# A change to a kernel

A Trainium2 kernel in Tile for eight cores. Each change is traced through the code before it is run; then its result is given, and at the end why.

## The inputs

From the reference program:

~~~python
D_MODEL = 1024
BATCH = 1
SEQ = 1024
DEPTH = 2
N_META = 16
D_CONV = 512
CONV_A_WIDTH = 3
DN_HEADS = 4
DN_HEAD_DIM = 128
DN_DIM = DN_HEADS * DN_HEAD_DIM
DN_CONV_WIDTH = 4
DN_CHUNK = 64
D_MIX = D_CONV + DN_DIM
IN_DIM = 3 * D_CONV + 4 * DN_DIM + 2 * DN_HEADS
SWA_HEADS = 16
SWA_KV_HEADS = 4
SWA_HEAD_DIM = 64
SWA_WINDOW = 128
SWA_BLOCK = 128
D_FF = 2816
FFN_CONV_WIDTH = 3
EPS = 1e-6
N_EVEN = (DEPTH + 1) // 2
N_ODD = DEPTH // 2
kernel_name = "hybrid_shortconv_gdn_swa_convffn_meta"
_drawn_inputs = setup_float32
def setup_float32(seed: int = 0) -> dict:
    key = jax.random.key(0)
    ks = jax.random.split(key, 24)
    nrm = lambda k, s, scale: jax.random.normal(k, s, jnp.float32) * scale
    gain = lambda k, s: 1.0 + 0.05 * jax.random.normal(k, s, jnp.float32)
    dt = jnp.exp(jax.random.uniform(ks[7], (N_EVEN, DN_HEADS), jnp.float32, np.log(1e-3), np.log(1e-1)))
    return {
        "x": nrm(ks[0], (BATCH, SEQ, D_MODEL), 1.0),
        "meta_tokens": nrm(ks[1], (N_META, D_MODEL), 1.0),
        "attn_norm_w": gain(ks[2], (DEPTH, D_MODEL)),
        "ffn_norm_w": gain(ks[3], (DEPTH, D_MODEL)),
        "mix_w_in": nrm(ks[4], (N_EVEN, D_MODEL, IN_DIM), D_MODEL ** -0.5),
        "conv_a_w": nrm(ks[5], (N_EVEN, CONV_A_WIDTH, D_CONV), CONV_A_WIDTH ** -0.5),
        "dn_conv_w": nrm(ks[6], (N_EVEN, DN_CONV_WIDTH, 3 * DN_DIM), DN_CONV_WIDTH ** -0.5),
        "dn_a_log": jnp.log(jax.random.uniform(ks[8], (N_EVEN, DN_HEADS), jnp.float32, 1.0, 16.0)),
        "dn_dt_bias": dt + jnp.log(-jnp.expm1(-dt)),
        "dn_norm_w": gain(ks[9], (N_EVEN, DN_HEAD_DIM)),
        "mix_w_out": nrm(ks[10], (N_EVEN, D_MIX, D_MODEL), D_MIX ** -0.5),
        "swa_wq": nrm(ks[11], (N_ODD, D_MODEL, SWA_HEADS * SWA_HEAD_DIM), D_MODEL ** -0.5),
        "swa_wk": nrm(ks[12], (N_ODD, D_MODEL, SWA_KV_HEADS * SWA_HEAD_DIM), D_MODEL ** -0.5),
        "swa_wv": nrm(ks[13], (N_ODD, D_MODEL, SWA_KV_HEADS * SWA_HEAD_DIM), D_MODEL ** -0.5),
        "swa_q_norm_w": gain(ks[14], (N_ODD, SWA_HEAD_DIM)),
        "swa_k_norm_w": gain(ks[15], (N_ODD, SWA_HEAD_DIM)),
        "swa_sinks": nrm(ks[16], (N_ODD, SWA_HEADS), 0.5),
        "swa_wo": nrm(ks[17], (N_ODD, SWA_HEADS * SWA_HEAD_DIM, D_MODEL), (SWA_HEADS * SWA_HEAD_DIM) ** -0.5),
        "ffn_w_up": nrm(ks[18], (DEPTH, D_MODEL, 2 * D_FF), D_MODEL ** -0.5),
        "ffn_conv_w": nrm(ks[19], (DEPTH, FFN_CONV_WIDTH, D_FF), FFN_CONV_WIDTH ** -0.5),
        "ffn_w_down": nrm(ks[20], (DEPTH, D_FF, D_MODEL), D_FF ** -0.5),
    }
def setup_float32(seed=0):
    import zlib
    import numpy as np
    out = dict(_drawn_inputs(seed))
    spreads = {}
    factors = {'swa_q_norm_w': 8.0, 'swa_k_norm_w': 8.0, 'swa_sinks': 8.0}
    for name, (base, spread) in spreads.items():
        noise = np.random.default_rng([zlib.crc32(name.encode()), seed]).standard_normal(out[name].shape)
        drawn = base * np.exp(spread * noise) if base else spread * noise
        out[name] = __import__('jax').numpy.asarray(drawn.astype(out[name].dtype))
    for name, factor in factors.items():
        out[name] = (out[name] * factor).astype(out[name].dtype)
    return out
def setup_inputs():
    return {k: jnp.asarray(v).astype(jnp.bfloat16) for k, v in setup_float32(0).items()}
~~~

## The kernel

This version passes the check below. Parts that the changes do not touch are left out, as marked.

~~~python
import numpy as np
import ml_dtypes
from concourse import mybir, bass
from concourse.libnrt import PhysicalAddress, get_dma_mask_from_physical, logical_to_physical_core_id
from concourse.kernels.custom_comms.operand import DstId, remote_transfer
BF = mybir.dt.bfloat16
F16 = mybir.dt.float16
F32 = mybir.dt.float32
AF = mybir.ActivationFunctionType
OP = mybir.AluOpType
GROUPS = [list(range(8))]
EPS = 1e-6
T = 520
C = 104
NCH = 5
HALO0 = 10
W0 = T + HALO0
HF = 8
EXT = 144
KW = 247
CAXES = ("core_b", "hbm")
NEG = -1e30
TW = (312, 208)
TO = (0, 312)
def input_shard_spec():
    return {
        "conv_a_w": (None, None, CAXES),
        "dn_a_log": (None, CAXES),
        "dn_dt_bias": (None, CAXES),
        "mix_w_out": (None, None, CAXES),
        "swa_wq": (None, None, CAXES),
        "swa_wk": (None, None, CAXES),
        "swa_wv": (None, None, CAXES),
        "swa_sinks": (None, CAXES),
        "swa_wo": (None, None, CAXES),
        "ffn_conv_w": (None, None, CAXES),
        "ffn_w_down": (None, CAXES, None),
    }
def _tables():
    bf = ml_dtypes.bfloat16
    ident = np.eye(128, dtype=bf)
    j = np.arange(C)[:, None]
    i = np.arange(C)[None, :]
    incl = (j <= i).astype(bf)
    strict = (j < i).astype(bf)
    lv = []
    for b in (1, 2, 4, 8, 16, 32, 64):
        lv.append(((i // (2 * b) == j // (2 * b)) & ((i // b) % 2 == 1) & ((j // b) % 2 == 0)).astype(bf))
    cm = np.zeros((128, 9, C), dtype=bf)
    for n, m in enumerate([incl, strict] + lv):
        cm[:C, n] = m
    triu = np.zeros((128, 2, C), dtype=np.float32)
    triu[:C, 0] = (j <= i)
    triu[:C, 1] = np.eye(C)
    blk = np.zeros((128, 128), dtype=bf)
    blk[:64, :64] = 1
    blk[64:, 64:] = 1
    consts = np.concatenate([ident, blk, np.ones((128, 128), bf), cm.reshape(128, -1)], axis=1)
    am = np.full((8, C, NCH, KW), NEG, dtype=np.float32)
    for r in range(8):
        s = r // 4
        for t in range(NCH):
            q = T * s + C * t + np.arange(C)[:, None]
            kk = T * s + C * t - 127 + np.arange(231)[None, :]
            ok = (kk >= 16) & (q - kk >= 0) & (q - kk < 128)
            am[r, :, t, :231][ok] = 0.0
            mk = np.arange(16)[None, :]
            okm = mk <= q
            am[r, :, t, 231:][okm] = 0.0
    am = am.astype(bf).reshape(8 * C, NCH * KW)
    sm = np.zeros((8, 128, 2), dtype=np.float32)
    sm[4:, :, 0] = 1.0
    sm[:4, :, 1] = 1.0
    sel = np.zeros((8, 8, 2, 128), dtype=np.float32)
    for r in range(8):
        for q in range(8):
            sel[r, q, int(q // 4 != r // 4)] = 1.0
    return consts, triu, am, sm.reshape(8 * 128, 2), sel.reshape(64, 256)
def _send(tc, cc, sem, plan):
    for arm in tc.SwitchCoreId([mybir.EngineType.Pool], n=512):
        base = arm.logical - arm.logical % 8
        me = arm.logical % 8
        taken = 0
        trs = []
        todo = plan(me)
        order = sorted(range(len(todo)), key=lambda q: (todo[q][0] // 4 == me // 4))
        for q in order:
            dr, ne, src, dst = todo[q]
            pd = logical_to_physical_core_id((base + dr) % 128, arm.node_id_4 & 1, trn_type="TRN2")
            free = get_dma_mask_from_physical(arm.pa.phys, pd) & ~taken
            es = [e for e in range(16) if free >> e & 1][:ne]
            assert len(es) == ne, (me, dr, hex(free))
            m = sum(1 << e for e in es)
            taken |= m
            pa = PhysicalAddress.from_phys(pd)
            trs.append(remote_transfer(dst_ids=[DstId(rid=pa.rid, pnc=pa.pnc)], dma_engine_mask=m,
                                       remote_sem=sem.sem, src=src, dst=dst))
        if trs:
            cc.remote_dma_fused(trs)
def kernel(tc, ins, outs):
    nc = tc.nc
    consts_np, triu_np, am_np, sm_np, sel_np = _tables()
    d_const = nc.inline_tensor(consts_np, name="k_const")
    d_triu = nc.inline_tensor(triu_np.reshape(128, -1), name="k_triu")
    d_am = nc.inline_tensor(am_np, name="k_am")
    d_sm = nc.inline_tensor(sm_np, name="k_sm")
    d_sel = nc.inline_tensor(sel_np, name="k_sel")
    pid = nc.sync.partition_id()
    cc_ = pid % 4
    ss_ = pid // 4
    with tc.sbuf_pool(name="sb", bufs=1) as sb, tc.psum_pool(name="pp", bufs=1) as pp:
        stack = [sb]
        opened = {}
        def push(name):
            cm_ = tc.sbuf_pool(name=name, bufs=1, reuse_waits="tile")
            opened[name] = cm_
            stack.append(cm_.__enter__())
        def pop(name):
            stack.pop()
            opened[name].__exit__(None, None, None)
        def st(name, shape, dt=F16, **kw):
            return stack[-1].tile(shape, dt, name=name, **kw)
        def P2(name="p2"):
            return pp.tile([128, 2, 512], F32, name=name, tag="p2", bufs=3)
        def P1(name="p1", dt=F32):
            return pp.tile([128, 512 if dt == F32 else 1024], dt, name=name, tag="p1", bufs=2)
        rS = st("rS", [128, 128])
        rBig = st("rBig", [128, 22 * T], BF)
        rYa = rBig[:, 0:4 * T].rearrange("p (c t) -> p c t", c=4)
        rYp = [rBig[:, 4 * T:4 * T + 4 * TW[0]].bitcast(F16).rearrange("p (c t) -> p c t", c=4),
               rBig[:, 4 * T + 4 * TW[0]:8 * T].bitcast(F16).rearrange("p (c t) -> p c t", c=4)]
        rR0 = rBig[:, 8 * T:14 * T].rearrange("p (j m t) -> p j m t", j=3, m=2)
        o1 = 14 * T + 8 * TW[0]
        rOp = [rBig[:, 14 * T:o1].bitcast(F16).rearrange("p (c i t) -> p c i t", c=4, i=2),
               rBig[:, o1:22 * T].bitcast(F16).rearrange("p (c i t) -> p c i t", c=4, i=2)]
        rF = rBig[0:C, 0:8 * NCH * 256].rearrange("p (r n f) -> p r n f", r=8, n=NCH)
        hx = [st(f"hx{n}", [128, 2, 4, T]) for n in range(2)]
        hx.append(hx[0])
        hq = [st(f"hq{n}", [8, T], F32) for n in range(3)]
        hext_n = [HF, EXT, HF]
        he = [st(f"he{n}", [128, 4, 2, hext_n[n]]) for n in range(3)]
        rR1 = st("rR1", [128, 3, 2, T], BF)
        rR = [rR0, rR1[:]]
        res = st("res", [128, 2, T], F32)
        id16 = st("id16", [128, 128])
        con = st("con", [128, 3 * 128 + 9 * C], BF)
        tri = st("tri", [128, 2, C], F32)
        sm = st("sm", [128, 2], F32)
        NR = 70
        pr = st("pr", [NR, 128], BF)
        pr2 = st("pr2", [NR, 128], BF)
        nc.gpsimd.memset(pr2[:], 0.0)
        prm = st("prm", [128, NR], F32)
        gsc = st("gsc", [C, 2], BF)
        snk = st("snk", [C, 4], BF)
        wout = st("wout", [128, 4, 2, 256], BF)
        wup = [st("wup0", [128, 8, 2, 704], BF), None]
        wdn = [st("wdn0", [128, 6, 4, 256], BF), None]
        sel = st("sel", [8, 2, 128], F32)
        mhalf = st("mhalf", [128, 1], F32)
        nc.gpsimd.memset(mhalf[:], -0.5)
        epc = st("epc", [128, 2], F32)
        nc.gpsimd.memset(epc[:, 0:1], EPS)
        nc.gpsimd.memset(epc[:, 1:2], 4 * EPS)
        push("pA0")
        hnT = st("hnT", [128, 8, W0])
        win = st("win", [128, 8, 7, 128], BF)
        wba = st("wba", [128, 8, 2], BF)
        dgc = st("dgc", [128, 15, 128], BF)
        xr = st("xr", [106, 5, 256], BF)
        fAr = st("fAr", [26, 256], BF)
        fBr = st("fBr", [26, 256], BF)
        nc.gpsimd.memset(fAr[:], 0.0)
        push("pA1")
        x = ins["x"][0]
        meta = ins["meta_tokens"]
        dma = nc.sync.dma_start
        xt = st("xt", [106, 5, 1024], BF)
        fA = st("fA", [26, 1024], BF)
        fB = st("fB", [26, 1024], BF)
        nc.vector.memset(fA[:], 0.0)
        xc = bass.ds(cc_ * 256, 256)
        dma(out=xt[:, 1, :], in_=x[bass.ds(ss_ * 520 + 80, 106), :])
        dma(out=xt[:, 2, :], in_=x[bass.ds(ss_ * 520 + 186, 106), :])
# ... lines 185 to 195 left out
        def load_win(g):
            dma(out=win[:, :, g, :], in_=wiv[:, :, g, bass.ds(cc_ * 128, 128)])
# ... lines 198 to 231 left out
        for l in range(2):
            for tp in range(3):
                r0 = 32 + 18 * l + 6 * tp
                sd(out=pr2[r0:r0 + 5, :], in_=ins["ffn_conv_w"][l, tp, 0:640].rearrange("(k p) -> k p", p=128))
                sd(out=pr2[r0 + 5:r0 + 6, 0:64], in_=ins["ffn_conv_w"][l, tp:tp + 1, 640:704])
        sd(out=snk[:], in_=ins["swa_sinks"][0:1, :].broadcast_to([C, 4]))
        def load_ffn(l):
            v = ins["ffn_w_up"][l].rearrange("(k p) (g f) -> p k g f", p=128, g=2)
            for k in range(8):
                dma(out=wup[l][:, k], in_=v[:, k, :, bass.ds(cc_ * 704, 704)])
            for q in range(4):
                col = ((pid + (1 + q)) % 4) * 256
                dma(out=wdn[l][:, 0:5, q, :],
                    in_=ins["ffn_w_down"][l, 0:640, bass.ds(col, 256)].rearrange("(k p) d -> p k d", p=128))
                dma(out=wdn[l][0:64, 5, q, :], in_=ins["ffn_w_down"][l, 640:704, bass.ds(col, 256)])
        load_ffn(0)
        with tc.collective(
            replica_groups=GROUPS,
            shared_outs=[rS[:], rBig[:], rR1[:]] + [t[:] for t in hx[:2] + hq + he],
            sems=24,
        ) as cc:
            sems = list(cc.sems)
            def ag(src, dst_of, n_eng=4):
                return lambda r: [(4 * (r // 4) + j, n_eng, src, dst_of(r % 4)) for j in range(4)]
            V, A, PE, G = nc.vector, nc.scalar, nc.tensor, nc.gpsimd
            def rsq(o, i, scale, eps):
                e = {EPS: 0, 4 * EPS: 1}[eps]
                A.activation(o, i, AF.Sqrt, scale=scale, bias=epc[0:o.shape[0], e:e + 1])
                V.reciprocal(o, o)
            V.tensor_scalar(out=fB[:], in0=fB[:], scalar1=sm[0:26, 0:1], scalar2=None, op0=OP.mult)
            V.scalar_tensor_tensor(out=xt[0:26, 0, :], in0=fA[:], scalar=sm[0:26, 1:2], in1=fB[:], op0=OP.mult, op1=OP.add)
            V.tensor_copy(id16[:], ident)
            ptp = P1("ptp", BF)
            PE.transpose(ptp[:, 0:8], pr[0:8, :], ident[0:8, 0:8])
            V.tensor_copy(prm[:, 0:8], ptp[:, 0:8])
            ssq0 = st("ssq0", [106, 5], F32)
            junk = st("junk", [128, 1024])
            rs0 = st("rs0", [106, 5], F32)
            xn = st("xn", [106, 5, 1024])
            for t in (1, 2, 3, 4, 0):
                A.activation(junk[0:106, :], xt[:, t, :], AF.Square, accum_out=ssq0[:, t:t + 1])
                V.tensor_scalar(out=rs0[:, t:t + 1], in0=ssq0[:, t:t + 1], scalar1=1.0 / 1024, scalar2=EPS, op0=OP.mult, op1=OP.add)
# ... lines 274 to 283 left out
            def proj(g):
                p = P2(f"pj{g}")
                for hf in range(2):
                    for k in range(8):
                        PE.matmul(p[:, hf, 0:265], lhsT=win[:, k, g, :], rhs=hnT[:, k, 265 * hf:265 * hf + 265],
                                  start=(k == 0), stop=(k == 7))
                return p
# ... lines 291 to 296 left out
            def conv(src, q0, taps):
                p = P2("pcv")
                for hf in range(2):
                    for tp in range(taps):
                        o = HALO0 - (taps - 1) + tp + 260 * hf
                        PE.matmul(p[:, hf, 0:260], lhsT=dgc[:, q0 + tp, :], rhs=src[:, o:o + 260],
                                  start=(tp == 0), stop=(tp == taps - 1))
                return p
            def v2(ap):
                return ap.rearrange("p (a b) -> p a b", a=2)
            def silu2(p, name, dt=F16):
                th = st(name + "_th", [128, T], F32, tag="th", bufs=2)
                A.activation(v2(th[:]), p[:, :, 0:260], AF.Tanh, scale=0.5)
                y = st(name, [128, T], dt)
                V.scalar_tensor_tensor(out=v2(y[:]), in0=v2(th[:]), scalar=1.0, in1=p[:, :, 0:260], op0=OP.add, op1=OP.mult)
                return y
# ... lines 313 to 339 left out
            SL = [(n // 3, n % 3) for n in range(NCH)]
            BK = [(0, 0, 3), (1, 3, 2)]
            def slot(p, n, w=C, rows=128):
                b, q = SL[n]
                return p[0:rows, b, w * q:w * q + w]
            def bank(p, b, cnt, w=C, rows=128):
                return p[0:rows, b, 0:w * cnt].rearrange("p (n c) -> p n c", n=cnt)
# ... lines 347 to 362 left out
            DT = st("DT", [C, NCH, C], F32)
# ... lines 364 to 394 left out
            AT = st("AT", [C, NCH, C])
# ... lines 396 to 402 left out
            Y = st("Y0", [C, NCH, C], tag="invY", bufs=2)
            V.tensor_tensor(out=Y[:], in0=idb.broadcast_to([C, NCH, C]), in1=ATm[:, 0], op=OP.subtract)
            X = st("X0", [C, NCH, C], tag="invX", bufs=2)
# ... lines 406 to 411 left out
            for q in range(1, 7):
                pP = P2("pP")
                R = st(f"R{q}", [C, NCH, C], tag="invR", bufs=2)
# ... lines 415 to 425 left out
                if q < 6:
# ... lines 427 to 432 left out
                    X = Xn
                Y = Yn
# ... lines 435 to 450 left out
            QK = st("QK", [C, NCH, C])
# ... lines 452 to 456 left out
            for pr_ in ((0, 1), (2, 3), (4,)):
                pu = P1("pu")
                for q, n in enumerate(pr_):
                    PE.matmul(pu[0:C, 256 * q:256 * q + 256], lhsT=Y[:, n, :], rhs=vk[:, n, :], start=True, stop=True)
                A.activation(uw[:, pr_[0]:pr_[-1] + 1, :].rearrange("p a b -> p (a b)"), pu[0:C, 0:256 * len(pr_)], AF.Copy)
            MT = st("MT", [128, NCH, 128])
            pm = P2("pm")
            for n in range(1, NCH):
                PE.matmul(slot(pm, n, w=128), lhsT=uw[:, n, 128:256], rhs=kd[:, n, :], start=True, stop=True)
            for n in range(1, NCH):
                V.scalar_tensor_tensor(out=MT[:, n, :], in0=ident, scalar=edr[:, n, C - 1:C], in1=slot(pm, n, w=128),
                                       op0=OP.mult, op1=OP.subtract)
            SP = st("SP", [128, NCH + 1, 256])
            V.tensor_copy(SP[:, 0, 128:256], ident)
            p0 = P1("ps0")
            PE.matmul(p0[:, 0:128], lhsT=kd[:, 0, :], rhs=uw[:, 0, 0:128], start=True, stop=True)
            PE.matmul(p0[:, 128:256], lhsT=kd[:, 0, :], rhs=uw[:, 0, 128:256], start=True, stop=True)
            A.activation(SP[:, 1, 0:128], p0[:, 0:128], AF.Copy)
            V.scalar_tensor_tensor(out=SP[:, 1, 128:256], in0=ident, scalar=edr[:, 0, C - 1:C], in1=p0[:, 128:256],
                                   op0=OP.mult, op1=OP.subtract)
            for n in range(1, NCH):
                pS = P1("pS")
                PE.matmul(pS[:, 0:128], lhsT=kd[:, n, :], rhs=uw[:, n, 0:128], start=True, stop=False)
                PE.matmul(pS[:, 0:128], lhsT=MT[:, n, :], rhs=SP[:, n, 0:128], start=False, stop=True)
                if n < NCH - 1:
                    PE.matmul(pS[:, 128:256], lhsT=MT[:, n, :], rhs=SP[:, n, 128:256], start=True, stop=True)
                    V.tensor_copy(SP[:, n + 1, :], pS[:, 0:256])
                else:
                    V.tensor_copy(SP[:, n + 1, 0:128], pS[:, 0:128])
            _send(tc, cc, sems[0], lambda r: [((r + 4) % 8, 8, SP[:, NCH, 0:128], rS[:])])
            cc.wait_inc(sems[0], 8, acquire=[rS[:]])
            gi = st("gi", [128, W0])
            pg = proj(0)
            A.activation(v2(gi[:]), pg[:, :, 0:265], AF.Copy)
            pg = proj(2)
            gh = st("gh", [128, W0])
            V.tensor_tensor(out=v2(gh[:]), in0=v2(gi[:]), in1=pg[:, :, 0:265], op=OP.mult)
            pca = conv(gh, 12, 3)
            ca = st("ca", [128, T])
            A.activation(v2(ca[:]), pca[:, :, 0:260], AF.Copy)
            def proj_main(g):
                p = P2(f"pj{g}")
                for hf in range(2):
                    for k in range(8):
                        PE.matmul(p[:, hf, 0:260], lhsT=win[:, k, g, :], rhs=hnT[:, k, HALO0 + 260 * hf:HALO0 + 260 * hf + 260],
                                  start=(k == 0), stop=(k == 7))
                return p
            pg = proj_main(1)
            ya = st("ya", [128, T], BF)
            V.tensor_tensor(out=v2(ya[:]), in0=v2(ca[:]), in1=pg[:, :, 0:260], op=OP.mult)
            _send(tc, cc, sems[1], ag(ya[:], lambda c: rYa[:, c]))
            cc.wait_inc(sems[1], 16, acquire=[rYa])
            pz = proj_main(6)
            z2 = silu2(pz, "z2")
            hw = st("hw", [128, 1], F32)
            V.tensor_scalar(out=hw[:], in0=prm[:, 29:30], scalar1=0.5, scalar2=None, op0=OP.mult)
            V.tensor_scalar(out=z2[:], in0=z2[:], scalar1=hw[:], scalar2=None, op0=OP.mult)
            ptp = P1("ptp2", BF)
            PE.transpose(ptp[:, 0:NR], pr2[:], ident[0:NR, 0:NR])
            V.tensor_copy(prm[:, 8:14], ptp[:, 8:14])
            V.tensor_copy(prm[:, 30:NR], ptp[:, 30:NR])
            V.tensor_scalar(out=prm[:, 30:31], in0=prm[:, 30:31], scalar1=0.125, scalar2=None, op0=OP.mult)
            V.tensor_scalar(out=fBr[:], in0=fBr[:], scalar1=sm[0:26, 0:1], scalar2=None, op0=OP.mult)
            V.scalar_tensor_tensor(out=xr[0:26, 0, :], in0=fAr[:], scalar=sm[0:26, 1:2], in1=fBr[:], op0=OP.mult, op1=OP.add)
            for i in range(2):
                p = P1("prs", BF)
                for t in range(5):
                    PE.transpose(p[:, 106 * t:106 * t + 106], xr[:, t, 128 * i:128 * i + 128], ident[0:106, 0:106])
                A.activation(res[:, i, :], p[:, HALO0:W0], AF.Copy)
            pG = P2("pG")
            for n in range(NCH):
                PE.matmul(slot(pG, n), lhsT=uw[:, n, 128:256], rhs=QK[:, n, :], start=True, stop=True)
            GT = st("GT", [128, NCH, C])
# ... lines 530 to 532 left out
            for n in range(NCH):
                PE.matmul(slot(pR, n), lhsT=SP[:, n, 128:256], rhs=GT[:, n, :], start=True, stop=True)
            RT = st("RT", [128, NCH, C])
            for b, f, cnt in BK:
                A.activation(RT[:, f:f + cnt], bank(pR, b, cnt), AF.Copy)
            sA = st("sA", [128, 128])
            V.tensor_scalar(out=sA[:], in0=rS[:], scalar1=sm[:, 0:1], scalar2=None, op0=OP.mult)
            pO = P2("pO")
            for n in range(NCH):
                PE.matmul(slot(pO, n), lhsT=uw[:, n, 0:128], rhs=QK[:, n, :], start=True, stop=False)
                if n > 0:
                    PE.matmul(slot(pO, n), lhsT=SP[:, n, 0:128], rhs=GT[:, n, :], start=False, stop=False)
                PE.matmul(slot(pO, n), lhsT=sA[:], rhs=RT[:, n, :], start=False, stop=True)
            z3 = z2[:].rearrange("p (n c) -> p n c", n=NCH)
            for b, f, cnt in BK:
                osq = st("osq", [128, 3, C], BF, tag="osq", bufs=2)
                A.activation(osq[:, 0:cnt], bank(pO, b, cnt), AF.Square)
                pn = P1("pno")
                PE.matmul(pn[:, 0:C * cnt], lhsT=ones, rhs=osq[:, 0:cnt].rearrange("p n c -> p (n c)"), start=True, stop=True)
                orn = st("orn", [128, 3, C], F32, tag="orn", bufs=2)
                yb = st(f"yb{b}", [128, cnt, C])
                rsq(orn[:, 0:cnt].rearrange("p n c -> p (n c)"), pn[:, 0:C * cnt], 1.0 / 128, EPS)
                V.tensor_tensor(out=orn[:, 0:cnt], in0=orn[:, 0:cnt], in1=z3[:, f:f + cnt], op=OP.mult)
                V.tensor_tensor(out=yb[:], in0=orn[:, 0:cnt], in1=bank(pO, b, cnt), op=OP.mult)
                _send(tc, cc, sems[2 + b], ag(yb[:].rearrange("p a b -> p (a b)"), lambda c, b=b: rYp[b][:, c]))
                cc.wait_inc(sems[2 + b], 16, acquire=[rYp[b]])
            pop("pA2")
            pop("pA0")
            push("pB")
            wq = st("wq", [128, 8, 256], BF)
            dma(out=wq[:], in_=ins["swa_wq"][0].rearrange("(k p) f -> p k f", p=128))
            wkk = st("wkk", [128, 8, 128], BF)
            dma(out=wkk[:, :, 0:64], in_=ins["swa_wk"][0].rearrange("(k p) f -> p k f", p=128))
            dma(out=wkk[:, :, 64:128], in_=ins["swa_wk"][0].rearrange("(k p) f -> p k f", p=128))
            wv = st("wv", [128, 8, 64], BF)
            dma(out=wv[:], in_=ins["swa_wv"][0].rearrange("(k p) f -> p k f", p=128))
            amt = st("amt", [C, NCH, KW], BF)
            dma(out=amt[:].rearrange("p a b -> p (a b)"), in_=d_am[bass.ds(pid * C, C), :])
            wo = st("wo", [128, 4, 2, 256], BF)
            dma(out=wo[:].rearrange("p c i d -> p (c i) d"), in_=ins["swa_wo"][0].rearrange("(k p) d -> p k d", p=128))
            wup[1] = st("wup1", [128, 8, 2, 704], BF)
            wdn[1] = st("wdn1", [128, 6, 4, 256], BF)
            load_ffn(1)
            def out_proj(wt, groups):
                ps = [P2(f"po{m}") for m in range(2)]
# ... lines 578 to 582 left out
                for g in groups:
                    for m in range(2):
                        for (b, c, i, ap) in g:
                            PE.matmul(ps[m][:, b, 0:TW[b]], lhsT=wt[:, c, i, 128 * m:128 * m + 128], rhs=ap,
                                      start=(cnt[m][b] == 0), stop=(cnt[m][b] == tot[b] - 1))
                            cnt[m][b] += 1
                return ps
            hq_tiles = {}
            def residual_and_gather(idx, ps, tw, wcol, sg):
                to = (0, tw[0])
                n = hext_n[idx]
                hs = st(f"hs{idx}", [128, 2, T], tag="hs", bufs=2)
                sq = st(f"hsq{idx}", [128, 2, T], BF, tag="hsq")
                ex_ = st(f"hse{idx}", [128, 2, n])
                for m in range(2):
                    for b in range(2):
                        sl = slice(to[b], to[b] + tw[b])
                        V.tensor_tensor(out=res[:, m, sl], in0=res[:, m, sl], in1=ps[m][:, b, 0:tw[b]], op=OP.add)
                    V.tensor_scalar(out=hs[:, m, :], in0=res[:, m, :], scalar1=prm[:, wcol + m:wcol + m + 1], scalar2=None, op0=OP.mult)
                    _send(tc, cc, sg[m], ag(hs[:, m, :], lambda c, m=m: hx[idx][:, m, c]))
                    cc.wait_inc(sg[m], 16, acquire=[hx[idx][:, m]])
                    A.activation(sq[:, m, :], res[:, m, :], AF.Square)
                if n == HF:
                    V.tensor_copy(ex_[:], hs[:, :, T - HF:T])
                else:
                    V.tensor_copy(ex_[:, :, 0:16], hs[:, :, 0:16])
                    V.tensor_copy(ex_[:, :, 16:n], hs[:, :, T - 128:T])
                row = st(f"row{idx}", [1, T], F32, tag="row")
                for hf in range(2):
                    pq = P1("pq")
                    for m in range(2):
                        PE.matmul(pq[0:1, 0:260], lhsT=ones[:, 0:1], rhs=sq[:, m, 260 * hf:260 * hf + 260],
                                  start=(m == 0), stop=(m == 1))
                    A.activation(row[:, 260 * hf:260 * hf + 260], pq[0:1, 0:260], AF.Copy)
                def plan(r):
                    return ([(j, 1, row[:], hq[idx][r:r + 1, :]) for j in range(8)]
                            + [(4 * (1 - r // 4) + j, 1, ex_[:], he[idx][:, r % 4]) for j in range(4)])
                _send(tc, cc, sg[2], plan)
                cc.wait_inc(sg[2], 12, acquire=[hq[idx][:], he[idx][:]])
                rbc = st(f"rbc{idx}", [128, n + T], F32, tag="rbc")
                def emit_rbc():
                    pb_ = [P1("pbc0"), P1("pbc1")]
                    for hf in range(2):
                        PE.matmul(pb_[hf][:, 0:260], lhsT=sel[:, 0, :], rhs=hq[idx][:, 260 * hf:260 * hf + 260], start=True, stop=True)
                    if n == HF:
                        PE.matmul(pb_[0][:, 260:260 + n], lhsT=sel[:, 1, :], rhs=hq[idx][:, T - n:T], start=True, stop=True)
                    else:
                        PE.matmul(pb_[0][:, 260:276], lhsT=sel[:, 1, :], rhs=hq[idx][:, 0:16], start=True, stop=True)
                        PE.matmul(pb_[0][:, 276:404], lhsT=sel[:, 1, :], rhs=hq[idx][:, T - 128:T], start=True, stop=True)
                    rsq(rbc[:, n:n + 260], pb_[0][:, 0:260], 1.0 / 1024, EPS)
                    rsq(rbc[:, 0:n], pb_[0][:, 260:260 + n], 1.0 / 1024, EPS)
                    rsq(rbc[:, n + 260:], pb_[1][:, 0:260], 1.0 / 1024, EPS)
                return rbc, emit_rbc
            def ffn(l, idx, rbc, emit_rbc, sr_):
                H, E = hx[idx], he[idx]
                wu, wd = wup[l], wdn[l]
                cw = 32 + 18 * l
                push(f"pF{l}")
                act = st(f"act{l}", [128, 6, T], tag="act")
                def mm(p, M, lhs_of, i):
                    for hf in range(2):
                        for c in range(4):
                            PE.matmul(p[0:M, hf, 0:260], lhsT=lhs_of(2 * c + i), rhs=H[:, i, c, 260 * hf:260 * hf + 260],
                                      start=(i == 0 and c == 0), stop=(i == 1 and c == 3))
                def mmh(p, M, lhs_of):
                    for c in range(4):
                        for i in range(2):
                            PE.matmul(p[0:M, 0, 260:260 + HF], lhsT=lhs_of(2 * c + i), rhs=E[:, c, i, :],
                                      start=(c == 0 and i == 0), stop=(c == 3 and i == 1))
                tiles = []
                for m in range(6):
                    M = 128 if m < 5 else 64
                    for g in range(2):
                        tiles.append((m, M, g, lambda q, m=m, M=M, g=g: wu[:, q, g, 128 * m:128 * m + M]))
                pss = {}
                for n in range(3):
# ... lines 659 to 664 left out
                for n in range(12):
# ... lines 666 to 671 left out
                    if g == 0:
# ... lines 673 to 680 left out
                        V.scalar_tensor_tensor(out=cv[0:M], in0=gs[0:M, HF - 2:HF - 2 + T], scalar=prm[0:M, cw + m:cw + m + 1], in1=cv[0:M],
                                               op0=OP.mult, op1=OP.add)
                        sg = st("sg", [128, T], tag="sg", bufs=2)
                        A.activation(sg[0:M], cv[0:M], AF.Silu)
                        sr = st("sr", [128, T], F32, tag="sr", bufs=2)
                        G.tensor_tensor(out=sr[0:M], in0=sg[0:M], in1=rbc[0:M, HF:], op=OP.mult)
                    else:
                        V.tensor_tensor(out=v2(act[0:M, m, :]), in0=v2(sr[0:M]), in1=p[0:M, :, 0:260], op=OP.mult)
                pt = st(f"pt{l}", [128, 3, 2, T], BF, tag="pt")
                own = []
                for j in range(4):
                    for m in range(2):
                        p = P2("pdn")
                        for hf in range(2):
                            for k in range(6):
                                K = 128 if k < 5 else 64
                                PE.matmul(p[:, hf, 0:260], lhsT=wd[0:K, k, j, 128 * m:128 * m + 128],
                                          rhs=act[0:K, k, 260 * hf:260 * hf + 260], start=(k == 0),
                                          stop=(k == 5 and j < 3))
                        if j < 3:
                            if m:
                                V.tensor_copy(v2(pt[:, j, m, :]), p[:, :, 0:260])
                            else:
                                A.activation(v2(pt[:, j, m, :]), p[:, :, 0:260], AF.Copy)
                        else:
                            own.append(p)
                    if j < 3:
                        def planj(r, j=j):
                            return [(4 * (r // 4) + (r % 4 + 1 + j) % 4, 16, pt[:, j], rR[l][:, j])]
                        _send(tc, cc, sr_[j], planj)
                        cc.wait_inc(sr_[j], 16, acquire=[rR[l][:, j]])
                for j in range(3):
                    for m in range(2):
                        for hf in range(2):
                            PE.matmul(own[m][:, hf, 0:260], lhsT=ident, rhs=rR[l][:, j, m, 260 * hf:260 * hf + 260],
                                      start=False, stop=(j == 2))
                pop(f"pF{l}")
                return own
            ms = tc.manual_schedule(engines={mybir.EngineType.PE})
            ms.__enter__()
            ps = out_proj(wout, [[(b, c, 0, rYa[:, c, TO[b]:TO[b] + TW[b]]) for b in range(2) for c in range(4)]]
                          + [[(b, c, 1, rYp[b][:, c]) for c in range(4)] for b in range(2)])
            rbc, emit = residual_and_gather(0, ps, TW, 8, sems[4:7])
            ps = ffn(0, 0, rbc, emit, sems[7:10])
            rbc, emit = residual_and_gather(1, ps, (260, 260), 10, sems[10:13])
            H, E = hx[1], he[1]
            push("pAt")
            def qkv(p, lhs_of, M, i):
                for hf in range(2):
                    for c in range(4):
                        PE.matmul(p[0:M, hf, 0:260], lhsT=lhs_of(2 * c + i), rhs=H[:, i, c, 260 * hf:260 * hf + 260],
                                  start=(i == 0 and c == 0), stop=(i == 1 and c == 3))
            def qkve(p, lhs_of, M):
                for q in range(8):
                    c, i = q // 2, q % 2
                    PE.matmul(p[0:M, 0, 260:260 + EXT], lhsT=lhs_of(q), rhs=E[:, c, i, :], start=(q == 0), stop=(q == 7))
            def norm_sq(src, n, name):
                sq = st(name + "sq", [128, n], BF)
                V.tensor_tensor(out=sq[:], in0=src, in1=src, op=OP.mult)
                return sq
            def norm_mm(sq, n):
                p = P2("phn")
                half = n // 2
                for hf in range(2):
                    PE.matmul(p[:, hf, 0:half], lhsT=blk, rhs=sq[:, half * hf:half * hf + half], start=True, stop=True)
                return p
            def norm_fin(src, p, n, wcol, name):
                half = n // 2
                rn = st(name + "rn", [128, n], F32)
                rsq(v2(rn[:]), p[:, :, 0:half], 1.0 / 64, EPS)
                o = st(name, [128, n])
                V.scalar_tensor_tensor(out=o[:], in0=src, scalar=prm[:, wcol:wcol + 1], in1=rn[:], op0=OP.mult, op1=OP.mult)
                return o
            kl = lambda q: wkk[:, q, :]
            ql = [lambda q, m=m: wq[:, q, 128 * m:128 * m + 128] for m in range(2)]
            vl = lambda q: wv[:, q, :]
            pq_ = [P2("pq0"), P2("pq1")]
            pk = P2("pk")
# ... lines 759 to 768 left out
            for m in range(2):
                q1.append(st(f"q1{m}", [128, T]))
                V.tensor_tensor(out=v2(q1[m][:]), in0=pq_[m][:, :, 0:260], in1=v2(rbc[:, EXT:]), op=OP.mult)
                qsq.append(norm_sq(q1[m][:], T, f"qn{m}"))
            k1 = st("k1", [128, EXT + T])
            V.tensor_tensor(out=k1[:, 0:EXT], in0=pk[:, 0, 260:260 + EXT], in1=rbc[:, 0:EXT], op=OP.mult)
# ... lines 775 to 783 left out
            kn = norm_fin(k1[:], phk, EXT + T, 31, "kn")
            phq.append(norm_mm(qsq[1], T))
            qn.append(norm_fin(q1[1][:], phq[1], T, 30, "qn1"))
            v1 = st("v1", [64, EXT + T])
            V.tensor_tensor(out=v1[:, 0:EXT], in0=pv_[0:64, 0, 260:260 + EXT], in1=rbc[0:64, 0:EXT], op=OP.mult)
            V.tensor_tensor(out=v2(v1[:, EXT:]), in0=pv_[0:64, :, 0:260], in1=v2(rbc[0:64, EXT:]), op=OP.mult)
            mkv = []
            for src, P_, nm in ((kn, 128, "mk"), (v1, 64, "mv")):
                o = st(nm, [P_, 2, 16])
                V.tensor_scalar(out=o[:, 0], in0=src[0:P_, 0:16], scalar1=sm[0:P_, 0:1], scalar2=None, op0=OP.mult)
                V.scalar_tensor_tensor(out=o[:, 1], in0=src[0:P_, EXT:EXT + 16], scalar=sm[0:P_, 1:2], in1=o[:, 0], op0=OP.mult, op1=OP.add)
                mkv.append(o)
            kw = st("kw", [128, NCH, KW])
            vw = st("vw", [64, NCH, KW])
# ... lines 798 to 805 left out
            V.tensor_copy(snf[:].rearrange("p (e m) -> p e m", e=2), snk[:].rearrange("p (m e) -> p e m", m=2))
            oTp = [st(f"oT{b}", [128, 2, TW[b]]) for b in range(2)]
            def scores(t):
                psc = P2("psc")
                for m in range(2):
                    for e in range(2):
                        PE.matmul(psc[0:C, e, KW * m:KW * m + KW], lhsT=ident[0:C, 0:C], rhs=amt[:, t, :], start=True, stop=False)
                    for e in range(2):
                        PE.matmul(psc[0:C, e, KW * m:KW * m + KW], lhsT=qn[m][64 * e:64 * e + 64, C * t:C * t + C],
                                  rhs=kw[64 * e:64 * e + 64, t, :], start=False, stop=True)
                return psc
            def vtr(t):
                p = P1("pvt", F16)
                PE.transpose(p[:, 0:64], vw[:, t, 0:128], id16[0:64, 0:64])
                PE.transpose(p[0:119, 64:128], vw[:, t, 128:KW], id16[0:64, 0:64])
                V.tensor_copy(vt[:, t, 0, :], p[:, 0:64])
                V.tensor_copy(vt[0:119, t, 1, :], p[0:119, 64:128])
            def softmax(t, psc):
                sc4 = psc[0:C, :, 0:2 * KW].rearrange("p m (e k) -> p m e k", e=2)
                mx = st("mx", [C, 5, 4], F32, tag="mx", bufs=2)
                V.tensor_reduce(out=mx[:, 0].rearrange("p (m e) -> p m e", m=2), in_=sc4, axis=mybir.AxisListType.X, op=OP.max)
                V.tensor_tensor(out=mx[:, 0], in0=mx[:, 0], in1=snf[:], op=OP.max)
                V.tensor_scalar(out=mx[:, 1], in0=mx[:, 0], scalar1=-1.0, scalar2=None, op0=OP.mult)
# ... lines 829 to 838 left out
            def pv(t, Pm, dg):
                ppt = P2("ppt")
                for h in range(4):
                    PE.matmul(ppt[:, 0, C * h:C * h + C], lhsT=Pm[:, h, 0:128], rhs=dg[:, h, :], start=True, stop=True)
                    PE.matmul(ppt[0:119, 1, C * h:C * h + C], lhsT=Pm[:, h, 128:KW], rhs=dg[:, h, :], start=True, stop=True)
                pT = st("pT", [128, 2, 4 * C], tag="pT", bufs=2)
                A.activation(pT[:, 0, :], ppt[:, 0, 0:4 * C], AF.Copy)
                V.tensor_copy(pT[0:119, 1, :], ppt[0:119, 1, 0:4 * C])
                return pT
            def av(t, pT):
                po = P1("po")
                for h in range(4):
                    e, m = h // 2, h % 2
                    o = po[64 * e:64 * e + 64, C * m:C * m + C]
                    PE.matmul(o, lhsT=vt[:, t, 0, :], rhs=pT[:, 0, C * h:C * h + C], start=True, stop=False)
                    PE.matmul(o, lhsT=vt[0:119, t, 1, :], rhs=pT[0:119, 1, C * h:C * h + C], start=False, stop=True)
                b, q = t // 3, t % 3
                V.tensor_copy(oTp[b][:, :, C * q:C * q + C], po[:, 0:2 * C].rearrange("p (m c) -> p m c", m=2))
                if t in (2, 4):
                    _send(tc, cc, sems[13 + b], ag(oTp[b][:], lambda c: rOp[b][:, c]))
                    cc.wait_inc(sems[13 + b], 16, acquire=[rOp[b]])
            sc_ = {0: scores(0)}
            vtr(0)
            vtr(1)
            sm_ = {0: softmax(0, sc_[0])}
            sc_[1] = scores(1)
            for t in range(2, NCH):
                vtr(t)
            prev = None
            for t in range(NCH):
                if t + 1 < NCH:
                    sm_[t + 1] = softmax(t + 1, sc_[t + 1])
                pT = pv(t, *sm_[t])
                if t + 2 < NCH:
                    sc_[t + 2] = scores(t + 2)
                av(t, pT)
            ps = out_proj(wo, [[(b, c, i, rOp[b][:, c, i]) for c in range(4) for i in range(2)] for b in range(2)])
            pop("pAt")
            rbc, emit = residual_and_gather(2, ps, TW, 12, sems[15:18])
            ps = ffn(1, 2, rbc, emit, sems[18:21])
            hf_ = st("hfin", [128, 2, T])
            for m in range(2):
                V.tensor_tensor(out=v2(hf_[:, m, :]), in0=v2(res[:, m, :]), in1=ps[m][:, :, 0:260], op=OP.add)
            ob = st("ob", [C, NCH, 256], BF)
            for t in range(NCH):
                p = P1("pob", F16)
                for m in range(2):
                    PE.transpose(p[0:C, 128 * m:128 * m + 128], hf_[:, m, C * t:C * t + C], id16[:])
                if t % 2:
                    V.tensor_copy(ob[:, t, :], p[0:C, 0:256])
                else:
                    A.activation(ob[:, t, :], p[0:C, 0:256], AF.Copy)
            _send(tc, cc, sems[21], lambda r: [(0, 8, ob[:], rF[:, r])])
            for arm in tc.SwitchCoreId([mybir.EngineType.Pool], n=512):
                if arm.logical % 8 == 0:
                    cc.wait_inc(sems[21], 64, acquire=[rF])
            out = outs[0][0]
            for s in range(2):
                for t in range(NCH):
                    lo = 16 if (s == 0 and t == 0) else 0
                    r0 = T * s + C * t - 16
                    eng = nc.sync if t % 2 else nc.scalar
                    eng.dma_start(out=out[r0 + lo:r0 + C, :].rearrange("p (c f) -> p c f", c=4),
                                  in_=rF[lo:C, 4 * s:4 * s + 4, t, :])
            ms.__exit__(None, None, None)
            pop("pB")
~~~

## The check

Each version is built for the chip and then run in the instruction-level simulator with its race detector on. The run must end, and the outputs must be finite and agree with the reference within bounds. A version can fail by a data race, a semaphore race, a deadlock, NaN or inf, wrong values, a read of memory that it has not written, or a refusal by the build. The simulator fills memory that was never written with NaN and refuses most reads of bytes that still belong to an earlier tile. Tile gives a tile its slot at its first write; tiles of one tag take their slots in the order in which the code first writes them, while other ready work may be reordered; a deadlock over slots is found when the kernel is built.

## Change 1, to the kernel above

~~~diff
--- before.py
+++ after.py
@@ -20,6 +20,7 @@
 KW = 247
 CAXES = ("core_b", "hbm")
 NEG = -1e30
+NSEM = 22
 TW = (312, 208)
 TO = (0, 312)
 def input_shard_spec():
@@ -76,13 +77,25 @@
         for q in range(8):
             sel[r, q, int(q // 4 != r // 4)] = 1.0
     return consts, triu, am, sm.reshape(8 * 128, 2), sel.reshape(64, 256)
-def _send(tc, cc, sem, plan):
-    for arm in tc.SwitchCoreId([mybir.EngineType.Pool], n=512):
+def _flush(cc, locals_, keep):
+    for n, e in enumerate(locals_):
+        if e[1] and n < len(locals_) - keep:
+            cc.wait_inc(e[0], e[1], block_collective=True, acquire_for_writing=e[2])
+            e[1] = 0
+def _send(tc, cc, sem, plan, locals_):
+    _flush(cc, locals_, 1)
+    lsem = cc.sems[NSEM + len(locals_)]
+    srcs = []
+    for arm in tc.SwitchCoreId([mybir.EngineType.Pool], n=256):
         base = arm.logical - arm.logical % 8
         me = arm.logical % 8
         taken = 0
         trs = []
         todo = plan(me)
+        if not srcs:
+            for t in todo:
+                if not any(t[2] is q for q in srcs):
+                    srcs.append(t[2])
         order = sorted(range(len(todo)), key=lambda q: (todo[q][0] // 4 == me // 4))
         for q in order:
             dr, ne, src, dst = todo[q]
@@ -96,7 +109,9 @@
             trs.append(remote_transfer(dst_ids=[DstId(rid=pa.rid, pnc=pa.pnc)], dma_engine_mask=m,
                                        remote_sem=sem.sem, src=src, dst=dst))
         if trs:
-            cc.remote_dma_fused(trs)
+            cc.remote_dma_fused(trs, local_sem=lsem)
+            count = bin(taken).count("1")
+    locals_.append([lsem, count, srcs])
 def kernel(tc, ins, outs):
     nc = tc.nc
     consts_np, triu_np, am_np, sm_np, sel_np = _tables()
@@ -162,6 +177,9 @@
         epc = st("epc", [128, 2], F32)
         nc.gpsimd.memset(epc[:, 0:1], EPS)
         nc.gpsimd.memset(epc[:, 1:2], 4 * EPS)
+        ya = st("ya", [128, T], BF)
+        ybp = [st(f"yb{b}", [128, 3 - b, C]) for b in range(2)]
+        Sf = st("Sf", [128, 128])
         push("pA0")
         hnT = st("hnT", [128, 8, W0])
         win = st("win", [128, 8, 7, 128], BF)
@@ -248,9 +266,10 @@
         with tc.collective(
             replica_groups=GROUPS,
             shared_outs=[rS[:], rBig[:], rR1[:]] + [t[:] for t in hx[:2] + hq + he],
-            sems=24,
+            sems=2 * NSEM,
         ) as cc:
             sems = list(cc.sems)
+            lsems = []
             def ag(src, dst_of, n_eng=4):
                 return lambda r: [(4 * (r // 4) + j, n_eng, src, dst_of(r % 4)) for j in range(4)]
             V, A, PE, G = nc.vector, nc.scalar, nc.tensor, nc.gpsimd
@@ -482,9 +501,9 @@
                     PE.matmul(pS[:, 128:256], lhsT=MT[:, n, :], rhs=SP[:, n, 128:256], start=True, stop=True)
                     V.tensor_copy(SP[:, n + 1, :], pS[:, 0:256])
                 else:
-                    V.tensor_copy(SP[:, n + 1, 0:128], pS[:, 0:128])
-            _send(tc, cc, sems[0], lambda r: [((r + 4) % 8, 8, SP[:, NCH, 0:128], rS[:])])
-            cc.wait_inc(sems[0], 8, acquire=[rS[:]])
+                    V.tensor_copy(Sf[:], pS[:, 0:128])
+            _send(tc, cc, sems[0], lambda r: [((r + 4) % 8, 8, Sf[:], rS[:])], lsems)
+            cc.wait_inc(sems[0], 8, expected_ns=4500, acquire=[rS[:]])
             gi = st("gi", [128, W0])
             pg = proj(0)
             A.activation(v2(gi[:]), pg[:, :, 0:265], AF.Copy)
@@ -502,10 +521,9 @@
                                   start=(k == 0), stop=(k == 7))
                 return p
             pg = proj_main(1)
-            ya = st("ya", [128, T], BF)
             V.tensor_tensor(out=v2(ya[:]), in0=v2(ca[:]), in1=pg[:, :, 0:260], op=OP.mult)
-            _send(tc, cc, sems[1], ag(ya[:], lambda c: rYa[:, c]))
-            cc.wait_inc(sems[1], 16, acquire=[rYa])
+            _send(tc, cc, sems[1], ag(ya[:], lambda c: rYa[:, c]), lsems)
+            cc.wait_inc(sems[1], 16, expected_ns=4500, acquire=[rYa])
             pz = proj_main(6)
             z2 = silu2(pz, "z2")
             hw = st("hw", [128, 1], F32)
@@ -550,12 +568,12 @@
                 pn = P1("pno")
                 PE.matmul(pn[:, 0:C * cnt], lhsT=ones, rhs=osq[:, 0:cnt].rearrange("p n c -> p (n c)"), start=True, stop=True)
                 orn = st("orn", [128, 3, C], F32, tag="orn", bufs=2)
-                yb = st(f"yb{b}", [128, cnt, C])
+                yb = ybp[b]
                 rsq(orn[:, 0:cnt].rearrange("p n c -> p (n c)"), pn[:, 0:C * cnt], 1.0 / 128, EPS)
                 V.tensor_tensor(out=orn[:, 0:cnt], in0=orn[:, 0:cnt], in1=z3[:, f:f + cnt], op=OP.mult)
                 V.tensor_tensor(out=yb[:], in0=orn[:, 0:cnt], in1=bank(pO, b, cnt), op=OP.mult)
-                _send(tc, cc, sems[2 + b], ag(yb[:].rearrange("p a b -> p (a b)"), lambda c, b=b: rYp[b][:, c]))
-                cc.wait_inc(sems[2 + b], 16, acquire=[rYp[b]])
+                _send(tc, cc, sems[2 + b], ag(yb[:].rearrange("p a b -> p (a b)"), lambda c, b=b: rYp[b][:, c]), lsems)
+                cc.wait_inc(sems[2 + b], 16, expected_ns=4500, acquire=[rYp[b]])
             pop("pA2")
             pop("pA0")
             push("pB")
@@ -599,8 +617,8 @@
                         sl = slice(to[b], to[b] + tw[b])
                         V.tensor_tensor(out=res[:, m, sl], in0=res[:, m, sl], in1=ps[m][:, b, 0:tw[b]], op=OP.add)
                     V.tensor_scalar(out=hs[:, m, :], in0=res[:, m, :], scalar1=prm[:, wcol + m:wcol + m + 1], scalar2=None, op0=OP.mult)
-                    _send(tc, cc, sg[m], ag(hs[:, m, :], lambda c, m=m: hx[idx][:, m, c]))
-                    cc.wait_inc(sg[m], 16, acquire=[hx[idx][:, m]])
+                    _send(tc, cc, sg[m], ag(hs[:, m, :], lambda c, m=m: hx[idx][:, m, c]), lsems)
+                    cc.wait_inc(sg[m], 16, expected_ns=4500, acquire=[hx[idx][:, m]])
                     A.activation(sq[:, m, :], res[:, m, :], AF.Square)
                 if n == HF:
                     V.tensor_copy(ex_[:], hs[:, :, T - HF:T])
@@ -617,8 +635,8 @@
                 def plan(r):
                     return ([(j, 1, row[:], hq[idx][r:r + 1, :]) for j in range(8)]
                             + [(4 * (1 - r // 4) + j, 1, ex_[:], he[idx][:, r % 4]) for j in range(4)])
-                _send(tc, cc, sg[2], plan)
-                cc.wait_inc(sg[2], 12, acquire=[hq[idx][:], he[idx][:]])
+                _send(tc, cc, sg[2], plan, lsems)
+                cc.wait_inc(sg[2], 12, expected_ns=4500, acquire=[hq[idx][:], he[idx][:]])
                 rbc = st(f"rbc{idx}", [128, n + T], F32, tag="rbc")
                 def emit_rbc():
                     pb_ = [P1("pbc0"), P1("pbc1")]
@@ -707,8 +725,8 @@
                     if j < 3:
                         def planj(r, j=j):
                             return [(4 * (r // 4) + (r % 4 + 1 + j) % 4, 16, pt[:, j], rR[l][:, j])]
-                        _send(tc, cc, sr_[j], planj)
-                        cc.wait_inc(sr_[j], 16, acquire=[rR[l][:, j]])
+                        _send(tc, cc, sr_[j], planj, lsems)
+                        cc.wait_inc(sr_[j], 16, expected_ns=4500, acquire=[rR[l][:, j]])
                 for j in range(3):
                     for m in range(2):
                         for hf in range(2):
@@ -855,8 +873,8 @@
                 b, q = t // 3, t % 3
                 V.tensor_copy(oTp[b][:, :, C * q:C * q + C], po[:, 0:2 * C].rearrange("p (m c) -> p m c", m=2))
                 if t in (2, 4):
-                    _send(tc, cc, sems[13 + b], ag(oTp[b][:], lambda c: rOp[b][:, c]))
-                    cc.wait_inc(sems[13 + b], 16, acquire=[rOp[b]])
+                    _send(tc, cc, sems[13 + b], ag(oTp[b][:], lambda c: rOp[b][:, c]), lsems)
+                    cc.wait_inc(sems[13 + b], 16, expected_ns=4500, acquire=[rOp[b]])
             sc_ = {0: scores(0)}
             vtr(0)
             vtr(1)
@@ -876,6 +894,7 @@
             pop("pAt")
             rbc, emit = residual_and_gather(2, ps, TW, 12, sems[15:18])
             ps = ffn(1, 2, rbc, emit, sems[18:21])
+            _flush(cc, lsems, 0)
             hf_ = st("hfin", [128, 2, T])
             for m in range(2):
                 V.tensor_tensor(out=v2(hf_[:, m, :]), in0=v2(res[:, m, :]), in1=ps[m][:, :, 0:260], op=OP.add)
@@ -888,10 +907,11 @@
                     V.tensor_copy(ob[:, t, :], p[0:C, 0:256])
                 else:
                     A.activation(ob[:, t, :], p[0:C, 0:256], AF.Copy)
-            _send(tc, cc, sems[21], lambda r: [(0, 8, ob[:], rF[:, r])])
-            for arm in tc.SwitchCoreId([mybir.EngineType.Pool], n=512):
+            _send(tc, cc, sems[21], lambda r: [(0, 8, ob[:], rF[:, r])], lsems)
+            for arm in tc.SwitchCoreId([mybir.EngineType.Pool], n=256):
                 if arm.logical % 8 == 0:
-                    cc.wait_inc(sems[21], 64, acquire=[rF])
+                    cc.wait_inc(sems[21], 64, expected_ns=4500, acquire=[rF])
+            _flush(cc, lsems, 0)
             out = outs[0][0]
             for s in range(2):
                 for t in range(NCH):
~~~

### Trace

1. The diff, hunk by hunk.
 - `NSEM = 22` is new.
 - `_flush` waits on recorded local semaphores. `_send` gains `locals_`, flushes all but the newest entry, passes `local_sem=lsem`, and records `[lsem, count, srcs]`. The switch's `n` goes from 512 to 256.
 - `ya`, `ybp`, `Sf` are tiles of the outer pool `sb`.
 - `sems=24` becomes 44, and `lsems = []` is new.
 - The last state goes to `Sf` instead of `SP[:, NCH, 0:128]`.
 - The own `ya` tile is removed, and `yb` becomes `ybp[b]`.
 - Every `_send` gets `lsems`, and every remote wait gets `expected_ns=4500`.
 - `_flush(cc, lsems, 0)` appears after the second `ffn` and after the last remote wait.

2. Semaphore indices. Sends in code order use sems 0; 1; 2, 3; 4-6; 7-9; 10-12; 13, 14; 15-17; 18-20; 21, which is 22 sends. `lsem = cc.sems[NSEM + len(locals_)]` gives 22 on the first send, 33 on send 11, and 43 on the last. The highest index of 44 is 43. No local semaphore is shared by two sends, so the hazard the Trainium skill's DMA page gives for two DMAs in flight on one semaphore does not arise. 44 is also well under the 256 per core.

3. Does `count` fit every core? It is taken from the last arm's `taken`. Send 0: one transfer, 8 engines, 8 on every core. `ag`: four transfers of 4, so 16. The row/extension plan: 8 + 4 of one engine each, so 12. `planj`: 16. The last send: 8, core 0 sending to itself included. The assertion `len(es) == ne` and `& ~taken` make the masks disjoint and full, so the popcount is the same in each arm. The remote counts match under one increment per engine: 8, 16, 12, 16, and 8 x 8 = 64. A local count of the mask's bits uses the same convention for the sender.

4. Flush by hand. At send 0 the list is empty. At send 1, length 1, `n < 0` takes nothing. At send 2, entry 0 is waited for and set to 0. At send 11, entry 9 is waited for. At send 20, entry 18. The flush after `ffn` takes 19 and 20; the final one takes 21. `if e[1]` prevents a second wait on a used entry, so each of the 22 is met once.

5. Can a flush hang? Entry k is waited for before send k+2, and that send's DMA is already issued. The local completion needs this core's own engines and the destination's memory, not a peer's instruction. Each wait stands behind its own send, so no cycle among cores is built.

6. `srcs`: the first arm fills it. For `ag`, one AP object `src` serves four entries, and `is` removes the repeats. In `plan`, `row[:]` is evaluated per `j`, so eight AP objects over the same bytes may enter, plus four of `ex_[:]`. Later arms skip the block through `if not srcs`. The bytes named are the sources; repeats do not widen them.

7. Moved tiles. `Sf` is `[128, 128]` F16, as the old slice was. `SP[:, NCH, 0:128]` was read by the send only; the printed `pR` and `pO` loops read `SP[:, n]` with n up to 4. The write `V.tensor_copy(Sf[:], pS[:, 0:128])` precedes the send. `ybp` shapes are `[128, 3, C]` and `[128, 2, C]`, equal to `cnt` of `BK`; `V.tensor_tensor(out=yb[:], ...)` fills them whole. `ya` is filled by the V multiply before send 1. VectorE reading one PSUM operand and writing SBUF is legal.

8. Sources whose pool closes before the flush. Could new tiles overwrite bytes still being sent?
 - `yb0`, `yb1`: entry 2 is waited for at send 4, entry 3 at send 5, both after `pop("pA0")` and the DMAs into `pB`. They lie in `sb`, so `pB` does not take their bytes.
 - `pt0` is in `pF0`: entry 7 is flushed at send 9, entry 8 at send 10, entry 9 at send 11. `pop("pF0")` comes before sends 10 and 11, but `push("pAt")` comes after send 12. The waits are thus traced before the reuse.
 - `oTp` is in `pAt`: entries 13 and 14 are flushed at sends 15 and 16, after `pop("pAt")`, while `push("pF1")` comes after send 17.
 - `pt1`: entries 19 and 20 are flushed right after `pop("pF1")`, before `hf_`, which belongs to `pB`.
 So the order holds; what remains is whether a wait may name a tile of an already closed pool. Tile makes a tile's release depend on all its accessors, but no printed line shows that such a late access is admitted. This is a residual risk of a refusal.

9. Slot reuse inside `pB`. `hs` has 2 buffers: hs0 is sent at 4, 5 and flushed at 6, 7; hs2 is written just before send 15. `row` has one buffer: row0 goes at 6 and is flushed at 8; row1 is written after send 11. row1 goes at 12 and is flushed at 14; row2 comes after send 16. Each flush precedes the next write of the slot. `hse` tiles have their own names. No cycle: flush 8 waits for send 6 and stands behind send 7 of `pt0`, which lies behind PE work not waiting on row1.

10. Other sources overwritten early? `ob` is written once, and entry 21 is waited for. `ex_` goes with row. The received regions are unchanged, and their readers still follow `wait_inc(..., acquire=[...])`. `expected_ns` does not change a value or a count. Only core 0 waits for 64, as before.

11. Space. Growth of `sb` per partition: 1040 + 624 + 416 + 256 = 2336 bytes, kept through the `pAt` and `pF` phases where it was formerly released. The printed `sb` tiles come to about 106 KB and `pB` to about 65 KB. `pAt` and `pF` contain left-out tiles, so the peak cannot be formed; the printed `pAt` tiles suggest it is the tightest phase against about 208 KiB. A refusal for space is possible but not shown.

12. `n=256` on the switch: an arm holds one fused send or one wait. The printed lines give each arm little code, and the flush stands outside the arms. The Trainium skill does not say what this limit counts.

13. Weighing. Counts, indices, source contents and reuse order all close. The riskiest access is the late `acquire_for_writing` of `pt0` and `oTp` after their pools are popped; the closing fact is that sends 10, 11 and 15, 16 flush before `push("pAt")` and `push("pF1")`. Should it fail, a build refusal (closed pool or space) is likeliest, then a race on a source. The forecast is a pass with moderate confidence.

Verdict before the run: it passes the check (chance of passing: 64 in 100).

### Result

The version passed the check.

## Why change 1 passed

A near version failed with a data race:

~~~text
concourse.bass_interp.WorkerRaceCondition: Worker process crashed during simulation: 1 (exit code 1), 2 (exit code 1), 3 (exit code 1), 4 (exit code 1), 5 (exit code 1), 6 (exit code 1), 7 (exit code 1), 8 (exit code 1)
Worker 1 raised bass_rust.RaceCondition: Single-core race (core 0)
WRITE(snf_5057) without proper synchronization with prior op READ(pt0_3194) that updates collective_31_88 to 16, but this WRITE only waited on collective_31_88 >= 0. The prior op reads the source of core 0's remote-DMA group 10: 0 of 1 directions arrived. The prior op is SDMA packets on hostgen queue block 1 (after this core's REBASE #1) engines 0,1,2,3,4,5,6,7,8,9,10,11,12,13,14,15 (#9 on engine 0).
[cut]
~~~

From that version to this one (the hunks that bear on the fault; 5 others are left out):

~~~diff
--- before.py
+++ after.py
@@ -78,6 +78,13 @@
             sel[r, q, int(q // 4 != r // 4)] = 1.0
     return consts, triu, am, sm.reshape(8 * 128, 2), sel.reshape(64, 256)
+def _flush(cc, locals_, keep):
+    for n, e in enumerate(locals_):
+        if e[1] and n < len(locals_) - keep:
+            cc.wait_inc(e[0], e[1], block_collective=True, acquire_for_writing=e[2])
+            e[1] = 0
 def _send(tc, cc, sem, plan, locals_):
+    _flush(cc, locals_, 1)
     lsem = cc.sems[NSEM + len(locals_)]
+    srcs = []
     for arm in tc.SwitchCoreId([mybir.EngineType.Pool], n=256):
         base = arm.logical - arm.logical % 8
@@ -86,4 +93,8 @@
         trs = []
         todo = plan(me)
+        if not srcs:
+            for t in todo:
+                if not any(t[2] is q for q in srcs):
+                    srcs.append(t[2])
         order = sorted(range(len(todo)), key=lambda q: (todo[q][0] // 4 == me // 4))
         for q in order:
@@ -101,5 +112,5 @@
             cc.remote_dma_fused(trs, local_sem=lsem)
             count = bin(taken).count("1")
-    locals_.append((lsem, count))
+    locals_.append([lsem, count, srcs])
 def kernel(tc, ins, outs):
     nc = tc.nc
@@ -898,6 +912,5 @@
                 if arm.logical % 8 == 0:
                     cc.wait_inc(sems[21], 64, expected_ns=4500, acquire=[rF])
-            for ls, cnt in lsems:
-                cc.wait_inc(ls, cnt, block_collective=True)
+            _flush(cc, lsems, 0)
             out = outs[0][0]
             for s in range(2):
~~~

The easiest place to break was a source whose bytes go to another tile while its send is still reading them. `pt0` lives in `pF0`, which is popped inside `ffn`. `push("pAt")` can then take the bytes, and `snf` is one of its tiles.

The near version announced `local_sem=lsem` but had no `_flush`. Its only local waits were `for ls, cnt in lsems:` after the last remote wait, with no buffer named. Its run reports `WRITE(snf_5057)` against `READ(pt0_3194)`, with the write having waited only for `collective_31_88 >= 0`. The 31 fits `cc.sems[NSEM + len(locals_)]` with 22 + 9, likely the third `planj` send.

The rule is settled from the tools' source: `cc.wait_inc` orders this core's later accesses to the bytes of the buffers it names, and of these `acquire_for_writing` orders the later writes, not the reads. With `block_collective=True` it also runs as a Pool wait that holds this collective's later sends, signals and waits, but not a VectorE write such as that of `snf`. The remote wait names `rR[l][:, j]`, the receive area, so it did not protect the source.

In the passing version `_flush(cc, locals_, 1)` at the top of `_send` reaches entry 9 when send 11 is traced. There `acquire_for_writing=e[2]` makes later writes of those bytes wait for 16. `snf` is written after send 12, so it is covered. The simulator's pass does not show timing on a chip.

The trace in hindsight. The forecast was right. Step 8 decided it: `pt0` entries 7, 8, 9 are flushed at sends 9, 10, 11, before `push("pAt")`. The near version's message confirms that pair of places, and slot 31 agrees with step 2's numbering. Step 10 is inexact where it says that only core 0 waits for 64: the `cc.wait_inc` in the arm executes nothing, and the reads of `rF` after the join wait for 64 on every core, the join padding the count of the other cores. For the same reason the arm of step 12 holds a declaration and not a wait. The pass settles three doubts left open: a wait may name a tile of a popped pool (step 8), the added 2336 bytes fit (step 11), and `n=256` is enough (step 12). Step 11's `pAt` and `pF` sizes rested on left-out lines.

To carry over. When a send gets a local completion semaphore, check that a wait naming the source for writing is traced before any later tile can take those bytes, also after the source's pool is popped.
